# A change to a kernel

A Trainium2 kernel in Tile for eight cores. Each change is traced through the code before it is run; then its result is given, and at the end why.

## The inputs

From the reference program:

~~~python
D_MODEL = 1024
BATCH = 1
SEQ = 256
DEPTH = 1
MOBA_HEADS = 8
MOBA_HEAD_DIM = 64
MOBA_WIDTH = MOBA_HEADS * MOBA_HEAD_DIM
MOBA_BLOCK = 256
MOBA_TOPK = 3
MOBA_Q_CHUNK = 16
ROPE_THETA = 10000.0
GLA_HEADS = 4
GLA_DK = D_MODEL // 4
GLA_DV = D_MODEL // 2
GLA_HEAD_K = GLA_DK // GLA_HEADS
GLA_HEAD_V = GLA_DV // GLA_HEADS
GLA_GATE_RANK = 16
GLA_GATE_NORM = 16.0
GLA_CHUNK = 64
N_BRANCH = 2
RMS_EPS = 1e-6
NEG_INF = -1e30
IN_SPLITS = (
    MOBA_WIDTH, MOBA_WIDTH, MOBA_WIDTH, MOBA_WIDTH,
    GLA_DK, GLA_DK, GLA_DV, GLA_DV,
    GLA_GATE_RANK,
    D_MODEL, D_MODEL,
)
N_IN = sum(IN_SPLITS)
kernel_name = "hybrid_moba_gla_gated_merge"
_drawn_inputs = setup_float32
def setup_float32(seed: int = 0) -> dict:
    key = jax.random.key(0)
    ks = jax.random.split(key, 11)
    nrm = jax.random.normal
    return {
        "x": nrm(ks[0], (BATCH, SEQ, D_MODEL), jnp.float32),
        "norm_in_g": 1.0 + 0.01 * nrm(ks[1], (DEPTH, D_MODEL), jnp.float32),
        "w_in": nrm(ks[2], (DEPTH, D_MODEL, N_IN), jnp.float32) * D_MODEL ** -0.5,
        "b_merge": 0.01 * nrm(ks[3], (DEPTH, N_BRANCH, D_MODEL), jnp.float32),
        "w_gla_fg2": nrm(ks[4], (DEPTH, GLA_GATE_RANK, GLA_DK), jnp.float32) * GLA_GATE_RANK ** -0.5,
        "b_gla_fg": 0.1 * nrm(ks[5], (DEPTH, GLA_DK), jnp.float32),
        "gla_norm_g": 1.0 + 0.01 * nrm(ks[6], (DEPTH, GLA_HEAD_V), jnp.float32),
        "w_proj_a": nrm(ks[7], (DEPTH, MOBA_WIDTH, D_MODEL), jnp.float32) * MOBA_WIDTH ** -0.5,
        "w_proj_b": nrm(ks[8], (DEPTH, GLA_DV, D_MODEL), jnp.float32) * GLA_DV ** -0.5,
        "w_out": nrm(ks[9], (DEPTH, D_MODEL, D_MODEL), jnp.float32) * D_MODEL ** -0.5,
        "norm_f_g": 1.0 + 0.01 * nrm(ks[10], (D_MODEL,), jnp.float32),
    }
def setup_float32(seed=0):
    import zlib
    import numpy as np
    out = dict(_drawn_inputs(seed))
    spreads = {}
    factors = {'norm_in_g': 8.0,
     'b_merge': 43.487,
     'b_gla_fg': 4.095,
     'gla_norm_g': 60.027,
     'norm_f_g': 34.052}
    for name, (base, spread) in spreads.items():
        noise = np.random.default_rng([zlib.crc32(name.encode()), seed]).standard_normal(out[name].shape)
        drawn = base * np.exp(spread * noise) if base else spread * noise
        out[name] = __import__('jax').numpy.asarray(drawn.astype(out[name].dtype))
    for name, factor in factors.items():
        out[name] = (out[name] * factor).astype(out[name].dtype)
    return out
def setup_inputs():
    return {k: jnp.asarray(v).astype(jnp.bfloat16) for k, v in setup_float32(0).items()}
~~~

## The kernel

This version passes the check below.

~~~python
import ml_dtypes
import numpy as np
import concourse.bass as bass
from concourse import mybir
F32 = mybir.dt.float32
BF = mybir.dt.bfloat16
U16 = mybir.dt.uint16
ACT = mybir.ActivationFunctionType
ALU = mybir.AluOpType
AX = mybir.AxisListType
GROUPS = [list(range(8))]
COLS8 = ("core_a", "core_b", "hbm")
HEAD4 = ("core_a", "core_b")
EMAX = 2.0**115
def input_shard_spec():
    return {
        "w_proj_a": (None, None, COLS8),
        "w_proj_b": (None, None, COLS8),
        "w_out": (None, None, COLS8),
        "b_merge": (None, None, COLS8),
        "w_gla_fg2": (None, None, HEAD4),
        "b_gla_fg": (None, HEAD4),
        "gla_norm_g": (None, "hbm"),
        "norm_f_g": (COLS8,),
    }
def _rope_tables():
    half = 32
    inv = 1.0 / (10000.0 ** (np.arange(half, dtype=np.float64) / half))
    ang = np.arange(256, dtype=np.float64)[None, :] * inv[:, None]
    cos, sin = np.cos(ang), np.sin(ang)
    c = np.concatenate([cos, cos], 0)
    s = np.concatenate([sin, -sin], 0)
    return np.stack([c, s], 1).astype(ml_dtypes.bfloat16)
def kernel(tc, ins, outs):
    nc = tc.nc
    x, out = ins["x"][0], outs[0][0]
    rope = nc.inline_tensor(_rope_tables(), name="rope_tab")
    W = ins["w_in"][0].rearrange("(p k) n -> p k n", k=8)
    V, A, G, PE, SP = nc.vector, nc.scalar, nc.gpsimd, nc.tensor, nc.sync
    mm = PE.matmul
    with (
        tc.sbuf_pool(name="sb", bufs=1) as sb,
        tc.psum_pool(name="ps", bufs=8) as pp,
        tc.manual_schedule(),
    ):
        def ps(shape, dt=F32):
            return pp.tile(shape, dt, tag="ps", name="pst")
        def T(shape, dt, name):
            return sb.tile(shape, dt, name=name)
        OA = [T([128, 2, 256], BF, f"OA{h}") for h in range(2)]
        OB = T([128, 4, 256], BF, "OB")
        M = [T([128, 2, 256], BF, f"M{h}") for h in range(4)]
        F = [T([128, 8, 256], BF, f"F{h}") for h in range(2)]
        SQ = T([128, 8, 2], F32, "SQ")
        xt = [T([128, 1024], BF, f"xt{i}") for i in range(2)]
        g_in = T([128, 8], BF, "g_in")
        w_gf = T([128, 8, 32], BF, "w_gf")
        w_gqk = T([128, 8, 128], BF, "w_gqk")
        w_mqk = T([128, 8, 128], BF, "w_mqk")
        w_gv = T([128, 8, 128], BF, "w_gv")
        w_mv = T([128, 8, 64], BF, "w_mv")
        w_gate = T([128, 8, 128], BF, "w_gate")
        w_ga = T([128, 8, 128], BF, "w_ga")
        w_gb = T([128, 8, 128], BF, "w_gb")
        rt = T([128, 2, 256], BF, "rt")
        cst = T([128, 2, 320], BF, "cst")
        wpab = [T([128, 4, 128], BF, f"wpab{j}") for j in range(2)]
        wo = T([128, 8, 128], BF, "wo")
        xres = T([128, 2, 128], BF, "xres")
        wfg = T([128, 64], BF, "wfg")
        bfg = T([128, 64], BF, "bfg")
        gng = T([128, 1], BF, "gng")
        bm = T([128, 2], BF, "bm")
        gf = T([128, 128], BF, "gf")
        V.memset(wfg[:], 0.0)
        V.memset(w_gf[:, :, 16:32], 0.0)
        SP.dma_start(out=xt[0][:], in_=x[0:128, :])
        A.dma_start(out=g_in[:], in_=ins["norm_in_g"][0].rearrange("(p k) -> p k", k=8))
        A.dma_start(out=xt[1][:], in_=x[128:256, :])
        A.dma_start(out=w_gf[:, :, 0:16], in_=W[:, :, 3584:3600])
        A.preload_act_table_set("natural_log_exp_and_others")
        pid = SP.partition_id()
        par = pid % 2
        head = pid // 2
        def wload(tile, specs):
            at = 0
            for off, n in specs:
                SP.dma_start(out=tile[:, :, at : at + n], in_=W[:, :, bass.ds(off, n)])
                at += n
        wload(w_mqk, [(pid * 64, 64), (pid * 64 + 512, 64)])
        wload(w_gqk, [(head * 64 + 2048, 64), (head * 64 + 2304, 64)])
        SP.dma_start(out=rt[0:64], in_=rope[:, :, :])
        wload(w_gate, [(pid * 64 + 1536, 64), (pid * 64 + 3072, 64)])
        wload(w_gv, [(pid * 64 + 2560, 64), (head * 128 + 64 - par * 64 + 2560, 64)])
        wload(w_mv, [(pid * 64 + 1024, 64)])
        wload(w_gb, [(pid * 128 + 4624, 128)])
        wload(w_ga, [(pid * 128 + 3600, 128)])
        def mixed(w, a):
            return w.rearrange("(q a) n -> q a n", a=a)
        for w, t in (("w_proj_b", wpab[1]), ("w_proj_a", wpab[0])):
            SP.dma_start(out=t[:], in_=mixed(ins[w][0], 4))
        w_out = mixed(ins["w_out"][0], 8)
        ones = T([128, 128], BF, "ones")
        ident = T([128, 128], BF, "ident")
        onesf = T([128, 128], F32, "onesf")
        perm = T([128, 128], BF, "perm")
        tri = T([128, 128], BF, "tri")
        zero = T([128, 512], BF, "zero")
        V.memset(zero[:], 0.0)
        G.memset(ones[:], 1.0)
        G.affine_select(out=ident[:], in_=ones[:], pattern=[[-1, 128]], compare_op=ALU.is_equal, fill=0.0, base=0, channel_multiplier=1)
        G.dma_start(out=bfg[:], in_=ins["b_gla_fg"][0].partition_broadcast(128))
        for g in range(4):
            G.dma_start(out=wfg[32 * g : 32 * g + 16, :], in_=ins["w_gla_fg2"][0])
        G.dma_start(out=gng[64:128, :], in_=ins["gla_norm_g"][0].rearrange("(p o) -> p o", o=1))
        V.memset(onesf[:], 1.0)
        epsb = T([128, 1], F32, "epsb")
        V.memset(epsb[:], 1e-6)
        qb_, kb_, ql, kl = (T([128, 256], BF, n) for n in ("qb_", "kb_", "ql", "kl"))
        qa_, ka_ = (T([128, 128], BF, n) for n in ("qa_", "ka_"))
        for t in (qb_, kb_, ql, kl, qa_, ka_):
            V.memset(t[:], 0.0)
        Abd = T([128, 2, 128], BF, "Abd")
        Abo = T([128, 128], BF, "Abo")
        V.memset(Abd[:], 0.0)
        vm = [T([128, 128], BF, f"vm{i}") for i in range(2)]
        qkr = [T([128, 256], BF, f"qkr{s}") for s in range(2)]
        for i in range(2):
            V.memset(vm[i][:, 64:128], 0.0)
            V.memset(qkr[i][64:128, :], 0.0)
        def warm(n, w=512):
            t = ps([128, w])
            for _ in range(n):
                mm(t[:], zero[:, 0:128], zero[:, 0:w], start=True, stop=True, skip_group_check=True)
        warm(5)
        pv = perm[:].rearrange("p (b h i) -> p b h i", b=2, h=2)
        iv = ident[:].rearrange("p (b h i) -> p b h i", b=2, h=2)
        G.tensor_copy(pv[:, :, 0, :], iv[:, :, 1, :])
        G.tensor_copy(pv[:, :, 1, :], iv[:, :, 0, :])
        G.affine_select(out=tri[:], in_=zero[:, 0:128], pattern=[[-1, 128]], compare_op=ALU.is_ge, fill=-1e30, base=0, channel_multiplier=1)
        with tc.collective(replica_groups=GROUPS, shared_outs=[t[:] for t in (*OA, OB, *M)] + [F[0][0:64], F[1][64:128], SQ[:]], sems=10) as cc:
            s2, s4, s5, s6, *sm = cc.sems
            s1, s3 = sm[0:2], sm[2:6]
            sel = G.affine_select
            cq, ck = cst[:, 0], cst[:, 1]
            mid = T([128, 128], BF, "mid")
            upto = cq[:, 192:320]
            past = ck[:, 192:320]
            def blk(ap, side, w):
                return ap.rearrange("p (n h w) -> p n h w", h=2, w=w)[:, :, side, :]
            def tri3(ap, w):
                return ap.rearrange("p (n w) -> p n w", w=w)
            sel(out=upto, in_=ones[:], pattern=[[1, 128]], compare_op=ALU.is_ge, fill=0.0, base=0, channel_multiplier=-1)
            sel(out=tri3(mid[:], 64), in_=tri3(ones[:], 64), pattern=[[64, 2], [0, 64]], compare_op=ALU.is_ge, fill=0.0, base=31, channel_multiplier=-1)
            G.tensor_tensor(cq[:, 0:128], upto, mid[:], ALU.subtract)
            G.tensor_tensor(ck[:, 0:128], mid[:], upto, ALU.subtract)
            sel(out=past, in_=ones[:], pattern=[[-1, 128]], compare_op=ALU.is_ge, fill=0.0, base=-1, channel_multiplier=1)
            for w, at in ((64, 128),):
                n = 64 // w
                sel(out=tri3(cq[:, at : at + 64], w), in_=blk(upto, 1, w), pattern=[[-2 * w, n], [0, w]], compare_op=ALU.is_ge, fill=0.0, base=-w, channel_multiplier=1)
                sel(out=tri3(ck[:, at : at + 64], w), in_=blk(past, 0, w), pattern=[[2 * w, n], [0, w]], compare_op=ALU.is_ge, fill=0.0, base=w - 1, channel_multiplier=-1)
            G.dma_start(out=bm[:], in_=ins["b_merge"][0].rearrange("b p -> p b"))
            hT = T([128, 8, 256], BF, "hT")
            G8 = T([128, 8, 128], BF, "G8")
            ssq = T([128, 2], F32, "ssq")
            rstd = T([128, 2], F32, "rstd")
            lnx = T([128, 2], F32, "lnx")
            junk = T([128, 1024], BF, "junk")
            R = T([128, 256], F32, "R")
            dg = [T([128, 128], F32, f"dg{i}") for i in range(2)]
            rb = ps([128, 256])
            gfp = [ps([128, 128]) for _ in range(2)]
            V.tensor_copy(G8[:], g_in[:].unsqueeze(2).to_broadcast([128, 8, 128]))
            for i in range(2):
                xv = xt[i][:].rearrange("t (p k) -> t k p", k=8)
                for h in range(2):
                    tp = ps([128, 4, 128], BF)
                    ks = slice(4 * h, 4 * h + 4)
                    for k in range(4):
                        PE.transpose(tp[:, k, :], xv[:, 4 * h + k, :], ident[:])
                    V.tensor_tensor(hT[:, ks, 128 * i : 128 * i + 128], tp[:], G8[:, ks], ALU.mult)
            A.activation(junk[:], xt[0][:], ACT.Square, accum_out=ssq[:, 0:1])
            A.activation(junk[:], xt[1][:], ACT.Square, accum_out=ssq[:, 1:2])
            A.activation(lnx[:], ssq[:], ACT.Ln, bias=epsb[:], scale=1.0 / 1024)
            A.activation(rstd[:], lnx[:], ACT.Exp, scale=-0.5)
            A.mul(dg[0][:], ident[:], rstd[:, 0:1])
            gfT = [T([128, 128], BF, f"gfT{i}") for i in range(2)]
            for i in range(2):
                for k in range(2):
                    for g in range(4):
                        mm(gfp[i][32 * g : 32 * g + 32, :], w_gf[:, 2 * g + k, :], hT[:, 2 * g + k, 128 * i : 128 * i + 128], start=(k == 0), stop=(k == 1), tile_position=(0, 32 * g), skip_group_check=True)
                V.tensor_copy(gfT[i][:], gfp[i][:])
            def projT(w, n, between=None, at=4):
                t = ps([n, 256])
                for k in range(8):
                    if between and k == at:
                        between()
                    mm(t[:], w[:, k, :], hT[:, k, :], start=(k == 0), stop=(k == 7))
                return t
            def projN1(w, n, i, t=None):
                t = t or ps([128, n])
                for k in range(8):
                    mm(t[:], hT[:, k, 128 * i : 128 * i + 128], w[:, k, :], start=(k == 0), stop=(k == 7))
                return t
            gngf = T([128, 1], F32, "gngf")
            V.memset(gngf[0:64, :], 1.0)
            bmf = T([128, 2], F32, "bmf")
            def qkproj(w):
                t = ps([128, 256])
                def part(k0, k1):
                    for k in range(k0, k1):
                        mm(t[:], w[:, k, :], hT[:, k, :], start=(k == 0), stop=(k == 7))
                return t, part
            Sp = [ps([128, 128 + 128 * i]) for i in range(2)]
            for i in range(2):
                mm(Sp[i][:, 128 * i : 128 * i + 128], ident[:], tri[:], start=True, stop=False, skip_group_check=True)
            mqkp, mqkmm = qkproj(w_mqk)
            V.tensor_scalar(dg[1][:], ident[:], rstd[:, 1:2], None, ALU.mult)
            zp = [ps([128, 64]) for _ in range(2)]
            z = T([128, 2, 64], F32, "z")
            for i in range(2):
                mqkmm(0, 2 * i)
                mm(zp[i][:], gfT[i][:], wfg[:], start=True, stop=True)
                V.scalar_tensor_tensor(z[:, i], zp[i][:], rstd[:, i : i + 1], bfg[:], ALU.mult, ALU.add)
            mqkmm(2, 4)
            for i in (1, 0):
                mm(rb[:, 128 * i : 128 * i + 128], onesf[:], dg[i][:], start=True, stop=True)
            mqkmm(4, 8)
            za = T([128, 2, 64], F32, "za")
            L = T([128, 2, 64], BF, "L")
            V.tensor_scalar(za[:], z[:], -80.0, None, ALU.max)
            A.activation(za[:], za[:], ACT.Exp, scale=-1.0)
            V.tensor_scalar(z[:], z[:], 80.0, 0.0, ALU.add, ALU.min)
            V.tensor_copy(R[:], rb[:])
            A.activation(za[:], za[:], ACT.Ln, bias=1.0)
            G.tensor_copy(rt[64:128], rt[0:64])
            mqk = T([128, 256], BF, "mqk")
            t12 = T([128, 2, 256], BF, "t12")
            V.tensor_tensor(mqk[:], mqkp[:], R[:], ALU.mult)
            V.tensor_tensor(L[:], z[:], za[:], ALU.subtract)
            gqk = T([128, 256], BF, "gqk")
            gqkp, gqkmm = qkproj(w_gqk)
            gqkmm(0, 8)
            El = T([128, 256], BF, "El")
            Ev = T([128, 256], BF, "Ev")
            Dl = ps([128, 256])
            Dv = ps([128, 256])
            sides = [slice(0, 64), slice(64, 128)]
            for i in range(2):
                for a, pr in enumerate(sides):
                    mm(Dl[pr, 128 * i : 128 * i + 128], L[:, i], cst[:, a, 0:128], start=True, stop=True)
            A.activation(El[:], Dl[:], ACT.Exp, scale=1.0 / 16)
            for i in range(2):
                for a, pr in enumerate(sides):
                    mm(Dv[pr, 64 * i : 64 * i + 64], L[:, i], cst[:, a, 128:192], start=True, stop=True)
            for a, pr in enumerate(sides):
                mm(Dv[pr, 128:256], L[:, 1 - a], cst[:, a, 192:320], start=True, stop=True)
            A.activation(Ev[:], Dv[:], ACT.Exp, scale=1.0 / 16)
            V.tensor_tensor(t12[:], mqk[:].unsqueeze(1).to_broadcast([128, 2, 256]), rt[:], ALU.mult)
            V.tensor_tensor(gqk[:], gqkp[:], R[:], ALU.mult)
            qkp = ps([128, 256])
            def v4(ap, w, side):
                return ap.rearrange("p (n h w) -> p n h w", h=2, w=w)[:, :, side, :]
            def v3(ap, w):
                return ap.rearrange("p (n w) -> p n w", w=w)
            V.tensor_scalar(El[:], El[:], EMAX, 1.0 / EMAX, ALU.min, ALU.max)
            for t, pr in zip((ql, kl), sides):
                for j in range(2):
                    V.tensor_tensor(v4(t[sides[j], :], 64, j), v4(El[pr, :], 64, j), v4(gqk[pr, :], 64, j), ALU.mult)
            V.tensor_tensor(v4(qb_[0:64, :], 64, 1), v3(Ev[0:64, 0:128], 64), v4(gqk[0:64, :], 64, 1), ALU.mult)
            V.tensor_tensor(v4(kb_[0:64, :], 64, 0), v3(Ev[64:128, 0:128], 64), v4(gqk[64:128, :], 64, 0), ALU.mult)
            G.tensor_scalar(gngf[64:128, :], gng[64:128, :], 64e-6**-0.5, None, ALU.mult)
            G.tensor_tensor(qa_[0:64, :], Ev[0:64, 128:256], gqk[0:64, 128:256], ALU.mult)
            G.tensor_tensor(ka_[0:64, :], Ev[64:128, 128:256], gqk[64:128, 0:128], ALU.mult)
            mm(qkp[:], ident[:], t12[:, 0, :], start=True, stop=False)
            mm(qkp[:], perm[:], t12[:, 1, :], start=False, stop=True)
            gtp = projT(w_gate, 128)
            A.mul(qkr[0][0:64, :], qkp[sides[0], :], 0.125)
            A.copy(qkr[1][0:64, :], qkp[sides[1], :])
            qr, kr = qkr
            zg = T([128, 256], F32, "zg")
            zw = T([128, 256], F32, "zw")
            eg = T([128, 256], F32, "eg")
            Gt = T([128, 256], F32, "Gt")
            V.tensor_tensor(zg[:], gtp[:], R[:], ALU.mult)
            G.tensor_scalar(zw[:], zg[:], gngf[:], None, ALU.mult)
            G.tensor_copy(bmf[:], bm[:])
            A.activation(eg[:], zg[:], ACT.Exp, scale=-1.0)
            for i in range(2):
                for j in range(i + 1):
                    mm(Sp[i][:, 128 * j : 128 * j + 128], qr[:, 128 * i : 128 * i + 128], kr[:, 128 * j : 128 * j + 128], start=False, stop=(j == i), skip_group_check=True)
            Ap = ps([128, 2, 128])
            Ao = ps([128, 128])
            mm(Ao[:], ka_[:], qa_[:], start=True, stop=True)
            for f, (k_, q_) in enumerate(((kl, ql), (kb_, qb_))):
                for t in range(2):
                    c = slice(128 * t, 128 * t + 128)
                    mm(Ap[:, t, :], k_[:, c], q_[:, c], start=(f == 0 and t == 0), stop=(f == 1 and t == 1), skip_group_check=True)
            nmx = [T([128, 1], F32, f"nmx{i}") for i in range(2)]
            lsum = [T([128, 1], F32, f"lsum{i}") for i in range(2)]
            rl = [T([128, 1], F32, f"rl{i}") for i in range(2)]
            Pb = [T([128, 128 + 128 * i], BF, f"Pb{i}") for i in range(2)]
            def pmax(i):
                V.tensor_reduce(nmx[i][:], Sp[i][:], AX.X, ALU.max, negate=True)
            def pexp(i):
                A.activation(Pb[i][:], Sp[i][:], ACT.Exp, bias=nmx[i][:], accum_out=lsum[i][:])
            vg = [T([128, 128], BF, f"vg{i}") for i in range(2)]
            gvp = [projN1(w_gv, 128, i) for i in range(2)]
            hi = sides[1]
            sq = [T([128, 128], BF, f"sq{i}") for i in range(2)]
            mvp = [ps([128, 64]) for _ in range(2)]
            for i in range(2):
                projN1(w_mv, 64, i, mvp[i])
            pmax(0)
            pmax(1)
            V.tensor_scalar(eg[:], eg[:], 2.0**60, None, ALU.min)
            pexp(0)
            A.copy(Abo[:], Ao[:])
            V.copy_predicated(Abd[:], upto.bitcast(U16).unsqueeze(1).to_broadcast([128, 2, 128]), Ap[:])
            A.activation(eg[:], eg[:], ACT.Ln, bias=1.0)
            V.tensor_scalar(vg[0][:], gvp[0][:], rstd[:, 0:1], None, ALU.mult)
            pexp(1)
            V.reciprocal(rl[0][:], lsum[0][:])
            V.tensor_scalar(vg[1][:], gvp[1][:], rstd[:, 1:2], None, ALU.mult)
            A.activation(eg[:], eg[:], ACT.Exp, scale=-1.0)
            obp = [ps([128, 128]) for _ in range(2)]
            mm(obp[0][:], vg[0][:], Abd[:, 0], start=True, stop=True)
            mm(obp[1][:], vg[0][:], Abo[:], start=True, stop=False)
            mm(obp[1][:], vg[1][:], Abd[:, 1], start=False, stop=True)
            for i in range(2):
                A.activation(sq[i][:], obp[i][:], ACT.Square)
            V.reciprocal(rl[1][:], lsum[1][:])
            V.tensor_scalar(Pb[0][:], Pb[0][:], rl[0][:], None, ALU.mult)
            V.tensor_scalar(Pb[1][:], Pb[1][:], rl[1][:], None, ALU.mult)
            A.mul(vm[0][:, 0:64], mvp[0][:], rstd[:, 0:1])
            V.tensor_tensor(Gt[:], zw[:], eg[:], ALU.mult)
            V.tensor_scalar(vm[1][:, 0:64], mvp[1][:], rstd[:, 1:2], None, ALU.mult)
            zz = [T([128, 256], F32, f"zz{j}") for j in range(2)]
            def sig(j):
                V.tensor_tensor(zz[j][:], gp[j][:], R[:], ALU.mult)
                A.activation(zz[j][:], zz[j][:], ACT.Sigmoid, bias=bmf[:, j : j + 1])
            PT = T([128, 384], BF, "PT")
            lno = [T([128, 128], F32, f"lno{i}") for i in range(2)]
            ro = [T([128, 128], F32, f"ro{i}") for i in range(2)]
            obg = [T([128, 128], F32, f"obg{i}") for i in range(2)]
            oa = T([64, 256], BF, "oa")
            ob = T([128, 256], BF, "ob")
            ssp = [ps([128, 128]) for _ in range(2)]
            gp = [None, ps([128, 256])]
            PTp = ps([128, 384], BF)
            oap = ps([128, 256])
            def gb(k0, k1):
                for k in range(k0, k1):
                    mm(gp[1][:], w_gb[:, k, :], hT[:, k, :], start=(k == 0), stop=(k == 7))
            gb(0, 2)
            for i in range(2):
                mm(ssp[i][:], ones[:], sq[i][:], start=True, stop=True)
                A.activation(lno[i][hi], ssp[i][hi], ACT.Ln, bias=1.0, scale=1.0 / (128 * 64e-6))
            for j in range(3):
                PE.transpose(PTp[:, 128 * j : 128 * j + 128], (Pb[0][:] if j == 0 else Pb[1][:, 128 * j - 128 : 128 * j]), ident[:])
            for i in range(2):
                tk = slice(128 * i, 128 * i + 128)
                A.activation(ro[i][hi], lno[i][hi], ACT.Exp, scale=-0.5)
                V.tensor_tensor(obg[i][hi], obp[i][0:64, :], Gt[hi, tk], ALU.mult)
            V.tensor_copy(PT[:], PTp[:])
            for i in range(2):
                V.tensor_tensor(ob[hi, 128 * i : 128 * i + 128], obg[i][hi], ro[i][hi], ALU.mult)
            gb(2, 5)
            mm(oap[:], vm[0][:], PT[:, 0:256], start=True, stop=False, skip_group_check=True)
            mm(oap[:, 128:256], vm[1][:], PT[:, 256:384], start=False, stop=True, skip_group_check=True)
            gb(5, 8)
            V.tensor_tensor(oa[:], oap[0:64, :], Gt[0:64, :], ALU.mult)
            gp[0] = projT(w_ga, 128)
            A.preload_act_table_set("sigmoid_and_others")
            mg = T([128, 256], BF, "mg")
            fin = T([128, 256], BF, "fin")
            sqf = T([128, 2], F32, "sqf")
            MIX = "R (p a) t -> S (R p) a t"
            inc2 = cc.remote_dma_broadcast_einops(OB[:], ob[64:128, :], remote_sem=s2, repeat=MIX, sizes={"a": 4})
            inc1 = [
                cc.remote_dma_broadcast_einops(OA[h][:], oa[h::2], remote_sem=s1[h], repeat=MIX, sizes={"a": 2}) for h in range(2)
            ]
            for t in (xres[:, 0, 0:1], gf[:, 0:1], wo[:, 0, 0:1]):
                V.memset(t, 0.0)
            SP.dma_start(out=xres[:], in_=x.rearrange("(a p) d -> p a d", p=128)[:, :, bass.ds(pid * 128, 128)])
            SP.dma_start(out=gf[:], in_=ins["norm_f_g"][:].partition_broadcast(128))
            SP.dma_start(out=wo[:], in_=w_out)
            sig(1)
            sig(0)
            A.preload_act_table_set("natural_log_exp_and_others")
            ym = [[T([128, 128], BF, f"ym{j}{i}") for i in range(2)] for j in range(2)]
            yp = [[ps([128, 128]) for i in range(2)] for j in range(2)]
            toks = [slice(0, 128), slice(128, 256)]
            cc.wait_inc(s2, inc2, acquire=[OB[:]])
            for i in range(2):
                for a in range(4):
                    mm(yp[1][i][:], wpab[1][:, a, :], OB[:, a, toks[i]], start=(a == 0), stop=(a == 3))
                V.tensor_tensor(ym[1][i][:], yp[1][i][:], zz[1][:, toks[i]], ALU.mult)
            for h in range(2):
                cc.wait_inc(s1[h], inc1[h], acquire=[OA[h][:]])
                for i in range(2):
                    for a in range(2):
                        mm(yp[0][i][:], wpab[0][:, 2 * a + h, :], OA[h][:, a, toks[i]], start=(h == 0 and a == 0), stop=(h == 1 and a == 1))
            for i in range(2):
                V.tensor_tensor(ym[0][i][:], yp[0][i][:], zz[0][:, toks[i]], ALU.mult)
            for i in range(2):
                V.tensor_tensor(mg[:, toks[i]], ym[0][i][:], ym[1][i][:], ALU.add)
            inc3 = [
                cc.remote_dma_broadcast_einops(M[h][:], mg[h::4], remote_sem=s3[h], repeat=MIX, sizes={"a": 2}) for h in range(4)
            ]
            warm(7)
            op = [ps([128, 128]) for _ in range(3)]
            for j, i in enumerate((0, 1, 1)):
                mm(op[j][:], ident[:], xres[:, i], start=True, stop=False)
            for h in range(4):
                cc.wait_inc(s3[h], inc3[h], acquire=[M[h][:]])
                for j, i in enumerate((0, 1, 1)):
                    for a in range(2):
                        mm(op[j][:], M[h][:, a, toks[i]], wo[:, 4 * a + h, :], start=False, stop=(h == 3 and a == 1))
            for i in range(2):
                A.activation(junk[:, 0:128], op[2 * i][:], ACT.Square, accum_out=sqf[:, i : i + 1])
            for i in (1, 0):
                V.tensor_tensor(fin[:, toks[i]], op[i][:], gf[:], ALU.mult)
            inc5 = cc.remote_dma_broadcast_einops(SQ[:], sqf[:], remote_sem=s5, repeat="R p t -> S p R t")
            inc4 = [
                cc.remote_dma_broadcast_einops(F[h][sides[h]], fin[sides[h]], remote_sem=(s4, s6)[h], repeat="R p t -> S p R t")
                for h in range(2)
            ]
            cc.wait_inc(s5, inc5, acquire=[SQ[:]])
            tot = T([128, 2], F32, "tot")
            lnf = T([128, 2], F32, "lnf")
            rf = T([128, 2], F32, "rf")
            V.tensor_reduce(tot[:], SQ[:].rearrange("p r i -> p i r"), AX.X, ALU.add)
            A.activation(lnf[:], tot[:], ACT.Ln, bias=epsb[:], scale=1.0 / 1024)
            A.activation(rf[:], lnf[:], ACT.Exp, scale=-0.5)
            for h, pr in enumerate(sides):
                cc.wait_inc((s4, s6)[h], inc4[h], acquire=[F[h][pr]])
                yo = [T([128, 1024], BF, f"yo{h}{i}") for i in range(2)]
                def store(i, eng, c0=0, c1=1024):
                    t0 = 128 * i + 64 * h
                    eng.dma_start(out=out[t0 : t0 + 64, c0:c1], in_=yo[i][pr, c0:c1])
                for i, r0, eng in ((1, 4, A), (0, 0, V), (0, 4, V), (1, 0, V)):
                    src = F[h][pr, r0 : r0 + 4, 128 * i : 128 * i + 128]
                    dst = yo[i][pr, 128 * r0 : 128 * r0 + 512].rearrange("p (r d) -> p r d", r=4)
                    if eng is V:
                        V.tensor_scalar(dst, src, rf[pr, i : i + 1], None, ALU.mult)
                    else:
                        A.mul(dst, src, rf[pr, i : i + 1])
                    if h == 0 and i == 0:
                        store(0, G if r0 else SP, 128 * r0, 128 * r0 + 512)
                    elif eng is V and (i, r0) != (0, 0):
                        store(i, SP if i else G)
~~~

## The check

Each version is built for the chip and then run in the instruction-level simulator with its race detector on. The run must end, and the outputs must be finite and agree with the reference within bounds. A version can fail by a data race, a semaphore race, a deadlock, NaN or inf, wrong values, a read of memory that it has not written, or a refusal by the build. The simulator fills memory that was never written with NaN and refuses most reads of bytes that still belong to an earlier tile. Tile gives a tile its slot at its first write; tiles of one tag take their slots in the order in which the code first writes them, while other ready work may be reordered; a deadlock over slots is found when the kernel is built. The race detector takes semaphore waits and drains, with what follows from them, as order. Queue order serves between TensorE's matmuls and transposes, except in the row-tile case below; on another engine it does not order a compute instruction's write after an earlier compute instruction's read, whatever the distance. It also counts as data races, when nothing orders them, two engines on one PSUM bank and 32-partition quadrant, reads included; two matmuls from different row tiles of one tiling mode into one bank and quadrant; and two Pool instructions in which different Q7 cores both read or both write the same 16 partitions, the cores being counted from each operand's start partition. A wait on an engine's compute instruction covers its earlier compute instructions. Most reads of SBUF or PSUM bytes last written under another tensor's name are refused, padding included.

## Change 1, to the kernel above

~~~diff
--- before.py
+++ after.py
@@ -320,21 +320,19 @@
             A.activation(eg[:], eg[:], ACT.Ln, bias=1.0)
             V.tensor_scalar(vg[0][:], gvp[0][:], rstd[:, 0:1], None, ALU.mult)
             pexp(1)
-            V.reciprocal(rl[0][:], lsum[0][:])
             V.tensor_scalar(vg[1][:], gvp[1][:], rstd[:, 1:2], None, ALU.mult)
             A.activation(eg[:], eg[:], ACT.Exp, scale=-1.0)
             obp = [ps([128, 128]) for _ in range(2)]
             mm(obp[0][:], vg[0][:], Abd[:, 0], start=True, stop=True)
             mm(obp[1][:], vg[0][:], Abo[:], start=True, stop=False)
             mm(obp[1][:], vg[1][:], Abd[:, 1], start=False, stop=True)
-            for i in range(2):
-                A.activation(sq[i][:], obp[i][:], ACT.Square)
+            G.tensor_scalar(Pb[0][:], Pb[0][:], lsum[0][:], None, ALU.divide)
             V.reciprocal(rl[1][:], lsum[1][:])
-            V.tensor_scalar(Pb[0][:], Pb[0][:], rl[0][:], None, ALU.mult)
+            V.tensor_tensor(sq[0][:], obp[0][:], obp[0][:], ALU.mult)
             V.tensor_scalar(Pb[1][:], Pb[1][:], rl[1][:], None, ALU.mult)
+            A.activation(sq[1][:], obp[1][:], ACT.Square)
+            V.tensor_tensor(Gt[:], zw[:], eg[:], ALU.mult)
             A.mul(vm[0][:, 0:64], mvp[0][:], rstd[:, 0:1])
-            V.tensor_tensor(Gt[:], zw[:], eg[:], ALU.mult)
-            V.tensor_scalar(vm[1][:, 0:64], mvp[1][:], rstd[:, 1:2], None, ALU.mult)
             zz = [T([128, 256], F32, f"zz{j}") for j in range(2)]
             def sig(j):
                 V.tensor_tensor(zz[j][:], gp[j][:], R[:], ALU.mult)
@@ -352,20 +350,21 @@
             def gb(k0, k1):
                 for k in range(k0, k1):
                     mm(gp[1][:], w_gb[:, k, :], hT[:, k, :], start=(k == 0), stop=(k == 7))
-            gb(0, 2)
             for i in range(2):
                 mm(ssp[i][:], ones[:], sq[i][:], start=True, stop=True)
                 A.activation(lno[i][hi], ssp[i][hi], ACT.Ln, bias=1.0, scale=1.0 / (128 * 64e-6))
             for j in range(3):
                 PE.transpose(PTp[:, 128 * j : 128 * j + 128], (Pb[0][:] if j == 0 else Pb[1][:, 128 * j - 128 : 128 * j]), ident[:])
             for i in range(2):
+                A.activation(ro[i][hi], lno[i][hi], ACT.Exp, scale=-0.5)
+            A.mul(vm[1][:, 0:64], mvp[1][:], rstd[:, 1:2])
+            for i in range(2):
                 tk = slice(128 * i, 128 * i + 128)
-                A.activation(ro[i][hi], lno[i][hi], ACT.Exp, scale=-0.5)
                 V.tensor_tensor(obg[i][hi], obp[i][0:64, :], Gt[hi, tk], ALU.mult)
             V.tensor_copy(PT[:], PTp[:])
-            for i in range(2):
-                V.tensor_tensor(ob[hi, 128 * i : 128 * i + 128], obg[i][hi], ro[i][hi], ALU.mult)
-            gb(2, 5)
+            for i, eng in ((0, G), (1, V)):
+                eng.tensor_tensor(ob[hi, 128 * i : 128 * i + 128], obg[i][hi], ro[i][hi], ALU.mult)
+            gb(0, 5)
             mm(oap[:], vm[0][:], PT[:, 0:256], start=True, stop=False, skip_group_check=True)
             mm(oap[:, 128:256], vm[1][:], PT[:, 256:384], start=False, stop=True, skip_group_check=True)
             gb(5, 8)
~~~

### Trace

1. Hunks in order.
 - a: drops `V.reciprocal(rl[0][:], lsum[0][:])`, so `rl[0]` is no longer written.
 - b: the loop of ScalarE squares is split. `sq[0]` comes from `V.tensor_tensor(sq[0][:], obp[0][:], obp[0][:], ALU.mult)` and `sq[1]` stays an ACTIVATE. `Pb[0]` is normalised by `G.tensor_scalar(Pb[0][:], Pb[0][:], lsum[0][:], None, ALU.divide)`. The `Gt` product moves before the `vm[0]` line.
 - c: the VectorE write of `vm[1]` is dropped, and `A.mul(vm[1][:, 0:64], mvp[1][:], rstd[:, 1:2])` appears later.
 - d: `gb(0, 2)` moves after the transposes and becomes part of `gb(0, 5)`. This moves the first write of `gp[1]` in PSUM tag `ps`.
 - e: both `ro` activations now precede the `obg` products.
 - f: `ob[hi, 0:128]` is written by Pool, and `ob[hi, 128:256]` by VectorE.

2. Hunk a. Does anything still read `rl[0]`? The old reader was `V.tensor_scalar(Pb[0][:], Pb[0][:], rl[0][:], ...)`, which the diff removes. The surviving reader uses `rl[1][:]`, written by `V.reciprocal(rl[1][:], lsum[1][:])` just before it. `rl[0]` is a tile with no access at all, so no unwritten read follows.

3. Hunk b, the Pool divide. `Pb[0]` is [128,128] bf16 in SBUF, and `lsum[0]` is [128,1] fp32 in SBUF, written through `accum_out=lsum[i][:]` in `pexp(0)`. No operand is in PSUM, so Pool can reach them all. Tensor divided by scalar equals the old multiplication by the reciprocal, up to rounding. Input and output start at partition 0, so each Q7 core keeps its own 16 partitions. The transpose for `j == 0` reads `Pb[0]` afterwards, and Tile records that cross-engine dependency. Whether the Pool engine accepts `ALU.divide` with a pointer scalar is something the Trainium skill does not say; this remains a small build risk.

4. Hunk b, the square on VectorE. Where do the operands live? `obp = [ps([128, 128]) for _ in range(2)]`, and `ps` allocates from `tc.psum_pool(name="ps", bufs=8)`. So in0 and in1 of this `tensor_tensor` are both `obp[0]` in PSUM. Is that legal? The Trainium skill's PSUM page states that a VectorE instruction may take at most one tensor input from PSUM, and that given two, trn2 reads the second as zeros without an error. The exemptions are pointer scalars and the match-value pairs. Neither applies: in1 is a full [128,128] stream.

5. Do other lines of the kernel have this form? `V.tensor_tensor(obg[i][hi], obp[i][0:64, :], Gt[hi, tk], ALU.mult)` pairs PSUM with SBUF. `mqkp` is multiplied by `R`, an SBUF copy of `rb`. `gtp` and `gp[j]` are also multiplied by `R`. `op[i]` is multiplied by `gf`, and `tp` by `G8`. Each has one PSUM input. The new square is the only VectorE instruction with two.

6. What follows if the instruction is built and behaves as the chip does? `sq[0]` becomes obp × 0 = 0. Then `ssp[0]` = ones × 0 = 0, `lno[0]` = Ln(0 + 1.0) = 0, and `ro[0]` = Exp(0) = 1. The true value is (1 + ss/(128·64e-6))^-0.5, so the first 128 tokens of the GLA branch lose their RMS normalisation. The numbers stay finite, with `ob[hi, 0:128]` scaled wrongly. Tokens 128 to 255 are right, because `sq[1]` stays `A.activation(sq[1][:], obp[1][:], ACT.Square)`. A build that enforces the operand rule refuses the line before any of this.

7. Hunk c. `vm[1][:, 0:64]` is written by ScalarE from `mvp[1]` in PSUM into bf16 SBUF, with `rstd[:, 1:2]` as a pointer scale. The first reader is `mm(oap[:, 128:256], vm[1][:], PT[:, 256:384], ...)`, which comes later in the code. Columns 64:128 come from `V.memset(vm[i][:, 64:128], 0.0)`. This closes.

8. Hunk d, the slots. The relevant first writes are Ao, Ap, gvp0, gvp1, mvp0, mvp1, obp0, obp1, ssp0, ssp1, PTp, gp1, oap, gp0. When `oap` arrives, the tiles still live are at most obp0, obp1, mvp1, ssp0, ssp1, PTp, gp1 and oap itself: eight, against `bufs=8`. `mvp[0]` is released by `A.mul(vm[0]...)`, which needs none of the tiles later than `obp[1]`. Before `gp[0]`, `mvp[1]` is released by the moved `A.mul`, which waits only for earlier ScalarE work on `ssp`. Eight first writes back from ssp0 stands Ao, from ssp1 Ap, from PTp gvp0, from gp1 gvp1, from oap mvp0 and from gp0 mvp1; their readers all come earlier in code. No slot cycle appears.

9. Does the `gp[1]` group stay whole? `gb(0, 5)` runs k = 0..4 with `start` at 0, the `oap` matmuls write another tile and hence another bank, and `gb(5, 8)` runs 5, 6, 7 with `stop` at 7. All eight terms are present, once each.

10. Hunk e. `ro[i]` depends only on `lno[i]`, and `obg[i]` on `obp[i]` and `Gt`. `Gt` is written in hunk b, after `zw` and the final Exp of `eg`. The order is sound.

11. Hunk f. For i = 0, Pool reads `obg[0][hi]` and `ro[0][hi]`, both fp32 SBUF at partitions 64..127, and writes bf16 at `ob[hi, 0:128]`, also starting at 64. All operands share a start, so the cores agree. VectorE writes columns 128:256 only, so the writes are disjoint. `cc.remote_dma_broadcast_einops(OB[:], ob[64:128, :], ...)` reads the whole half and depends on both writers, which Tile tracks. No race is visible.

12. Weighing. The certain fault is the VectorE square with two PSUM tensor inputs, on every schedule. It is met as a refusal if the build enforces the operand rule, and otherwise as finite wrong values in tokens 0 to 127. A second, weaker route to a refusal is the Pool divide of step 3. Refusal comes before any simulation, so it ranks first; wrong values are the main alternative. The slots, accumulation groups and orders of the other hunks close. The forecast is a build refusal over `obp[0]` read twice from PSUM.

Verdict before the run: the build refuses it (chance of passing: 14 in 100).

### Result

The version was refused by the build.

~~~text
AssertionError: tensor_scalar on nc.gpsimd: op0=divide and op1=bypass must each be one of bypass, add, subtract, mult, max, min, is_equal, is_gt, is_ge, is_le, is_lt, the Pool engine's TENSOR_SCALAR op set (neuron-cc: NCC_IXCG966 "Instruction engine check failed (Pool)"; a bit-vector op pair is a Vector-engine-only form there, NCC_IBIR766). not_equal and the bit-vector ops run on nc.vector.tensor_scalar; divide, pow, mod and abs_max on neither engine's tensor_scalar
~~~

## Trying a fix

Step 3 named this risk: op0=divide is the Pool line on `Pb[0]` with `lsum[0]`, the only printed divide. The repair needs `rl[0]`'s reciprocal back, so Pool can use mult. Step 4's double PSUM read of `obp[0]` needs mending too; a ScalarE square reads it once.

~~~diff
--- before.py
+++ after.py
@@ -327,7 +327,8 @@
             mm(obp[1][:], vg[0][:], Abo[:], start=True, stop=False)
             mm(obp[1][:], vg[1][:], Abd[:, 1], start=False, stop=True)
-            G.tensor_scalar(Pb[0][:], Pb[0][:], lsum[0][:], None, ALU.divide)
+            V.reciprocal(rl[0][:], lsum[0][:])
+            G.tensor_scalar(Pb[0][:], Pb[0][:], rl[0][:], None, ALU.mult)
             V.reciprocal(rl[1][:], lsum[1][:])
-            V.tensor_tensor(sq[0][:], obp[0][:], obp[0][:], ALU.mult)
+            A.activation(sq[0][:], obp[0][:], ACT.Square)
             V.tensor_scalar(Pb[1][:], Pb[1][:], rl[1][:], None, ALU.mult)
             A.activation(sq[1][:], obp[1][:], ACT.Square)
~~~

Pool mult with a pointer scalar is the form `zw` already uses, and `rl[0]` is written just before its reader. The square becomes the form `sq[1]` has. No tile is added, and by step 8 the PSUM slots close within `bufs=8`. Pool's `ob` half reads tiles that no other Pool instruction reads. What remains is a fault that the refusal hid, most likely in the moved `gb` group or the split writes of `ob`. Chance of passing: 90 in 100.

The patched version passed the check.

The run confirms the patched version as a whole; it was not run on a chip. The patch cures the divide's refusal, and the Pool normalisation of `Pb[0]` stays. It gives up the VectorE square of `obp[0]` and the dropped reciprocal of `lsum[0]`. Another place to mend the square is a copy of `obp[0]` into SBUF as one of the two VectorE inputs. No run tested the square's repair, or any hunk, alone.

## Why change 1 failed

The deciding rule comes from the message: the builder admits a fixed set of ops to Pool's `tensor_scalar`, and checks it before anything is simulated. VectorE's form does not take the refused op either, so a change of engine alone would not have helped. Before the change, VectorE took the reciprocal and then multiplied, which stays inside the set.

The square breaks a separate rule, from the Trainium skill's PSUM page: one VectorE instruction takes at most one tensor input from PSUM. ScalarE's squares, with a single input, kept to it. Whether the build would have refused the VectorE square was not run.

On a chip. The build refuses this version, so no program exists and nothing reaches a chip.

The trace in hindsight. The outcome was forecast rightly, but mainly for a wrong cause: step 12 rests it on `obp[0]` read twice from PSUM. Step 3 held the line that was refused and left it as "a small build risk". False in step 12: "The forecast is a build refusal over `obp[0]`"; the message names the Pool op. Also false there: "A second, weaker route to a refusal is the Pool divide of step 3"; it is the route by which the build refused. The double PSUM read is absent from the patched version, where both squares are ScalarE activations.

To carry over. When elementwise work moves to Pool's `tensor_scalar`, check each ALU op, changed or not, against the set that the builder allows there; `divide` is outside it, while a reciprocal on VectorE followed by a Pool `mult` is accepted.
